# A change to a kernel

A Trainium2 kernel in raw Bass. Each change is traced through the code before it is run; then its result is given, and at the end why.

## The inputs

From the reference program:

~~~python
D_MODEL = 1024
BATCH = 1
SEQ = 512
DEPTH = 2
GRID_W = 64
CTX_LEN = 256
N_MOD = 9
D_FF = 2816
NORM_EPS = 1e-6
DN_HEADS = 4
DN_HEAD_DIM = 128
DN_WIDTH = DN_HEADS * DN_HEAD_DIM
DN_CHUNK = 64
SHORT_CONV = 5
DN_IN = 4 * DN_WIDTH + 4 * DN_HEADS
RW_HEADS = 8
RW_HEAD_DIM = 64
RW_WIDTH = RW_HEADS * RW_HEAD_DIM
DECAY_LORA = 64
ICLR_LORA = 64
GATE_LORA = 128
RW_GN_EPS = 64e-5
RW_IN = 3 * RW_WIDTH + 2 * DECAY_LORA + 2 * ICLR_LORA + GATE_LORA
MIX_WIDTH = DN_WIDTH + RW_WIDTH
N_IN = DN_IN + RW_IN
kernel_name = 'hybrid_deltanet_rwkv7_macaron_dit'
_drawn_inputs = setup_inputs
def setup_inputs(seed: int = 0) -> dict:
    key = jax.random.key(seed)
    ks = iter(jax.random.split(key, 32))
    nrm = lambda shape, scale: scale * jax.random.normal(next(ks), shape, jnp.float32)
    unif = lambda shape, lo, hi: jax.random.uniform(next(ks), shape, jnp.float32, lo, hi)
    dt = jnp.exp(unif((DEPTH, 2, DN_HEADS), math.log(1e-3), math.log(1e-1)))
    return {
        'x': nrm((BATCH, SEQ, D_MODEL), 1.0),
        'c': nrm((BATCH, D_MODEL), 1.0),
        'ctx': nrm((BATCH, CTX_LEN, D_MODEL), 1.0),
        'c_ctx': nrm((D_MODEL,), 1.0),
        'ada_w': nrm((DEPTH, D_MODEL, N_MOD * D_MODEL), D_MODEL ** -0.5),
        'ada_b': nrm((DEPTH, N_MOD * D_MODEL), 0.02),
        'norm_g': 1.0 + nrm((DEPTH, 3, D_MODEL), 0.05),
        'ffn_w13': nrm((DEPTH, 2, D_MODEL, 2 * D_FF), D_MODEL ** -0.5),
        'ffn_w2': nrm((DEPTH, 2, D_FF, D_MODEL), D_FF ** -0.5),
        'w_in': nrm((DEPTH, D_MODEL, N_IN), D_MODEL ** -0.5),
        'dn_conv': nrm((DEPTH, SHORT_CONV, 3 * DN_WIDTH), SHORT_CONV ** -0.5),
        'dn_a_log': jnp.log(unif((DEPTH, 2, DN_HEADS), 1.0, 16.0)),
        'dn_dt_bias': dt + jnp.log(-jnp.expm1(-dt)),
        'dn_norm': 1.0 + nrm((DEPTH, DN_HEAD_DIM), 0.05),
        'rw_mu': unif((DEPTH, 2, RW_IN), 0.0, 0.5),
        'rw_w0': unif((DEPTH, 2, RW_WIDTH), -5.5, -0.5),
        'rw_w2': nrm((DEPTH, 2, DECAY_LORA, RW_WIDTH), 0.1),
        'rw_a0': nrm((DEPTH, 2, RW_WIDTH), 0.1),
        'rw_a2': nrm((DEPTH, 2, ICLR_LORA, RW_WIDTH), 0.1),
        'rw_g2': nrm((DEPTH, GATE_LORA, RW_WIDTH), GATE_LORA ** -0.5),
        'rw_kk': 0.85 + nrm((DEPTH, RW_WIDTH), 0.05),
        'rw_ka': 1.0 + nrm((DEPTH, RW_WIDTH), 0.05),
        'rw_u': nrm((DEPTH, 2, RW_HEADS, RW_HEAD_DIM), 0.1),
        'rw_ln': jnp.stack([1.0 + nrm((DEPTH, RW_WIDTH), 0.05), nrm((DEPTH, RW_WIDTH), 0.01)], axis=1),
        'w_out': nrm((DEPTH, MIX_WIDTH, D_MODEL), MIX_WIDTH ** -0.5),
        'final_norm': 1.0 + nrm((D_MODEL,), 0.05),
    }
def setup_inputs(seed=0):
    import zlib
    import numpy as np
    out = dict(_drawn_inputs(seed))
    spreads = {}
    factors = {'rw_a0': 5.519, 'rw_u': 8.0}
    for name, (base, spread) in spreads.items():
        noise = np.random.default_rng([zlib.crc32(name.encode()), seed]).standard_normal(out[name].shape)
        drawn = base * np.exp(spread * noise) if base else spread * noise
        out[name] = jnp.asarray(drawn.astype(out[name].dtype))
    for name, factor in factors.items():
        out[name] = (out[name] * factor).astype(out[name].dtype)
    return out
~~~

## The kernel

This version passes the check below. Parts that the changes do not touch are left out, as marked.

~~~python
from contextlib import ExitStack
import concourse.bass as bass
from concourse import mybir
F32 = mybir.dt.float32
F32R = mybir.dt.float32r
ALU = mybir.AluOpType
ACT = mybir.ActivationFunctionType
P = 128
D_MODEL, SEQ, CTX, DEPTH, GRID_W = 1024, 512, 256, 2, 64
GRID_H = SEQ // GRID_W
T = CTX + SEQ
KT = D_MODEL // P
# ... lines 13 to 16 left out
DN_H, DN_W = 4, 512
# ... lines 18 to 21 left out
RW_CHUNKS = T // RW_C
# ... lines 23 to 28 left out
def build(nc, x, c, ctx, c_ctx, ada_w, ada_b, norm_g, ffn_w13, ffn_w2, w_in, dn_conv, dn_a_log, dn_dt_bias,
# ... lines 30 to 32 left out
    with es:
# ... lines 34 to 91 left out
        PS = es.enter_context(nc.psum_tensor("PS", [P, 8, 512], F32))
# ... lines 93 to 99 left out
        id_c = sb("id_c", [P, P // 2])
        upto_floor = sb("upto_floor", [P, P])
        HALVES = (slice(0, 64), slice(64, 128))
# ... lines 103 to 149 left out
        begc = region(sm + 288, 6, 8)
# ... lines 151 to 168 left out
        def bc(ap, axis, shape):
            return ap.unsqueeze(axis).broadcast_to(list(shape))
# ... lines 171 to 249 left out
        def pe_setup(pe):
# ... lines 251 to 258 left out
            for k in range(KT):
# ... lines 260 to 264 left out
                for t in range(6):
                    bank, at = (b, t * P) if t < 2 else (b + 1, (t - 2) * P)
# ... lines 267 to 413 left out
        RSTD = PS[:, 6:8, :].rearrange("p b c -> p (b c)")[:, CTX:]
# ... lines 415 to 464 left out
        def act_modulate(act, n, which, segs, y, split, split_weights, weights_first):
# ... lines 466 to 474 left out
            for k in range(KT):
                act.wait_ge(normed, KT * n + k + 1)
                for a0, w in segs:
                    s = 0 if a0 == 0 else 1
                    ins = nc.scalar.activation(y[:, k, a0:a0 + w], y[:, k, a0:a0 + w], ACT.Identity,
# ... lines 480 to 660 left out
        def act_ffn_norm(act, n, norm, which, segs):
# ... lines 662 to 666 left out
            for at, k in enumerate(K_ORDER):
                act.wait_ge(normed, KT * norm + at + 1)
                for a0, w in segs:
                    s = 0 if a0 == 0 else 1
                    ins = nc.scalar.activation(xn_ffn[:, k, a0:a0 + w], xn_ffn[:, k, a0:a0 + w], ACT.Identity,
# ... lines 672 to 801 left out
        def act_ffn(act, n, norm, segs):
# ... lines 803 to 806 left out
            def bank(f, r):
                return PS[:, 4 * (f % 2) + r, 0:half]
# ... lines 809 to 812 left out
            def first_out(f):
                piece_done(f, 1)
                sc.activation(temp(f, 0), bank(f, 0), ACT.Copy).then_inc(act_ready, 1)
# ... lines 816 to 821 left out
            def hidden_high(f, step):
                summed(f, step)
                sc.activation(hid_split[HI][:, tile_of(f), a:T], hid_flat[:, FF_MAX + tile_of(f), a:T],
                              ACT.Copy).then_inc(act_ready, 1)
            def x_high(i, step):
                act.wait_ge(combined, combined_of[n, 0] - SUMMED_X + step)
                raw = x3_raw if i == X_T3 else x_sums[:, i]
                sc.activation(x_split[HI][:, i, :, 0:half], raw[:, :, 0:half], ACT.Copy).then_inc(x_high_ready, 1)
# ... lines 830 to 845 left out
            def gates(f):
                piece_done(f, KH)
                sc.activation(temp(f, 0), bank(f, 0), ACT.Silu).then_inc(act_ready, 1)
                sc.activation(temp(f, 1), bank(f, 1), ACT.Silu).then_inc(act_ready, 1)
# ... lines 850 to 894 left out
        def dve_ffn(dve, n, norm, segs, which):
# ... lines 896 to 899 left out
            def bank(f, r):
                return PS[:, 4 * (f % 2) + r, 0:half]
# ... lines 902 to 940 left out
            def hidden_low(f):
                gated(f, 2 if lone(n) else 3 if whole(n, f) else 4)
                t = tile_of(f)
                v.tensor_tensor(hid_split[LO][:, t, a:T], hid_flat[:, FF_MAX + t, a:T], hid_split[HI][:, t, a:T].bitcast(F32),
                                ALU.subtract).then_inc(hidden_ready, 1)
            def sum_x():
# ... lines 947 to 949 left out
                combine(x_sums[:, X_T1, :, 0:half], y0[:, :, right], y0[:, :, left], ALU.subtract)
                combine(x3_raw[:, :, 0:half], y1[:, :, right], y0[:, :, right], ALU.subtract)
                dve.wait_ge(combined, sums + 1)
                combine(x_sums[:, X_T2, :, 0:half], y1[:, :, right], x_sums[:, X_T1, :, 0:half], ALU.subtract)
                dve.wait_ge(combined, sums + 3)
                combine(x_sums[:, X_T4, :, 0:half], y1[:, :, left], x_sums[:, X_T2, :, 0:half], ALU.subtract)
            def x_low(place, i):
                dve.wait_ge(x_high_ready, SPLIT_X[norm - 1] + KT + place + 1)
                raw = x3_raw if i == X_T3 else x_sums[:, i]
                v.tensor_tensor(x_split[LO][:, i, :, 0:half], raw[:, :, 0:half],
                                x_split[HI][:, i, :, 0:half].bitcast(F32), ALU.subtract).then_inc(x_low_ready, 1)
# ... lines 961 to 965 left out
            def add(part, k):
                dve.wait_ge(piece_used, piece_of[n, (part, 0)] + k + 1)
                for s, (a0, w) in enumerate(segs):
                    at = 0 if a0 == 0 else 1
                    c = (3 * which + 2) * KT + k
                    ins = v.scalar_tensor_tensor(h[:, k, a0:a0 + w], PS[:, 2 * (k % 2) + s, 0:w], mod[:, c, at:at + 1],
                                                 h[:, k, a0:a0 + w], ALU.mult, ALU.add)
                ins.then_inc(ffn_added, 1)
# ... lines 974 to 987 left out
            def products(f):
                gated(f, 1)
                combine(temp(f, UP_L), temp(f, GATE_L), bank(f, 2), ALU.mult)
                gated(f, 2)
                combine(temp(f, UP_R), temp(f, GATE_R), bank(f, 3), ALU.mult)
# ... lines 993 to 1048 left out
        def split_high(act, b, raw, pw=pw_split):
            nc.scalar.activation(pw[HI][:, b, :], raw.rearrange("p k c -> p (k c)"), ACT.Copy).then_inc(high_split, 1)
        def split_low(dve, b, raw, n, pw=pw_split):
            dve.wait_ge(high_split, n + 1)
            nc.vector.tensor_tensor(pw[LO][:, b, :], raw.rearrange("p k c -> p (k c)"),
                                    pw[HI][:, b, :].bitcast(F32), ALU.subtract).then_inc(low_split, 1)
# ... lines 1055 to 1086 left out
        def sp_proj_dn(sp, layer):
# ... lines 1088 to 1090 left out
            def load(place, b, t=None):
                sp.wait_ge(low_split, SPLIT0 + layer * SPLITS + place - 1)
                sp.dma_start(win_buf[:, b], w[:, :, bass.ds((place if t is None else t) * P, P)]).then_inc(win_landed[b], 16)
# ... lines 1094 to 1179 left out
        def act_proj_dn(act, layer):
# ... lines 1181 to 1190 left out
            def move(place):
                b = place % 2
                act.wait_ge(proj_summed, 2 + layer * PT + place + 1)
                nc.scalar.activation(pad[:, b, 2:2 + CTX], PS[:, 2 * b, 0:CTX], ACT.Copy)
                nc.scalar.activation(pad[:, b, 6 + CTX:6 + T], PS[:, 2 * b + 1, 0:SEQ], ACT.Copy).then_inc(proj_moved, 1)
# ... lines 1196 to 1221 left out
            nc.scalar.activation(ab_rows[:, 0:CTX], PS[0:16, 0, 0:CTX], ACT.Copy)
            nc.scalar.activation(ab_rows[:, CTX:T], PS[0:16, 1, 0:SEQ], ACT.Copy).then_inc(proj_moved, 1)
# ... lines 1224 to 1239 left out
            nc.scalar.activation(begc[:, :, :], gcum[:, :, :], ACT.Exp).then_inc(ab_act, 1)
# ... lines 1241 to 1244 left out
        def dve_proj_dn(dve, layer):
# ... lines 1246 to 1252 left out
            def convolve(i, b):
# ... lines 1254 to 1256 left out
                tap = lambda t: prm[:, layer, 1, bass.ds(B_CONV + t * 3 * NB + 2 * i + b, 1)]
# ... lines 1258 to 1268 left out
            def scale(u):
                dve.wait_ge(qk_spread, layer * 2 * NB + u + 1)
                q = qkv[:, u, :]
                if u < NB:
                    ins = v.scalar_tensor_tensor(q, q, P ** -0.5, RSTD, ALU.mult, ALU.mult)
                else:
                    ins = v.tensor_tensor(q, q, RSTD, ALU.mult)
                ins.then_inc(qk_scaled, 1)
# ... lines 1277 to 1296 left out
            v.tensor_tensor(t48a3, ag[:, :, :], bc(dn_rows[:, 1, :], 1, [P, 6, 8]), ALU.add).then_inc(ab_step, 1)
# ... lines 1298 to 1303 left out
            v.scalar_tensor_tensor(g_[:, :, :], t48a3, -1.0, bc(dn_rows[:, 0, :], 1, [P, 6, 8]),
# ... lines 1305 to 1311 left out
            v.tensor_tensor(begc[:, :, :], begc[:, :, :], bt[:, :, :], ALU.mult).then_inc(ab_step, 4)
# ... lines 1313 to 1317 left out
        NAMES = "KT QD VT UG EB DM DMT KTOK VTOK AT X Y S AV".split()
        dn = {name: [dnbuf(n, g) for g in range(2)] for n, name in enumerate(NAMES)}
        KTc, QD, VT, UG, EB, DM, DMT, KTOK, VTOK, AT, X, Y, S, AV = (dn[n] for n in NAMES)
        TD, QE = ([region(43776 + 1024 * n + 512 * g, DN_H, P) for g in range(2)] for n in range(2))
        ATTN = DM
        LEVELS_DN, LEVELS_RW = 7, 6
        XP, T6 = ([X[g].rearrange("p a b -> p (a b)")[:, 256 * n:256 * n + 256].rearrange("p (u t) -> p u t", u=DN_H)
                   for g in range(2)] for n in range(2))
        TP = [TD[g].rearrange("p a b -> p (a b)")[:, 0:128].rearrange("p (u t) -> p u t", u=DN_H) for g in range(2)]
        YP = [TD[g].rearrange("p a b -> p (a b)")[:, 256:512].rearrange("p (u t) -> p u t", u=DN_H) for g in range(2)]
        def even(t, l, axes="p u"):
            v = t.rearrange(f"{axes} (b s j) -> {axes} b s j", s=2, j=1 << l)
            return v[:, :, :, 0, :] if axes == "p u" else v[:, :, 0, :]
        def packed(t, l):
            return t.rearrange("p (u b j) -> p u b j", u=4, j=1 << l)
        def blocks(b, p=slice(0, P)):
            return PS[p, b, 0:256].rearrange("p (u t) -> p u t", u=DN_H)
        def level_mask(l):
            m = even(level[:, l, :], l, "p")
            return bc(m, 1, [P, 4, m.shape[1], m.shape[2]])
        STEPS = 6 + RW_CHUNKS
        XS = 6 * (LEVELS_DN - 1) + RW_CHUNKS * LEVELS_RW
        TS = XTS = XS - RW_CHUNKS
# ... lines 1341 to 1350 left out
        a_ready, attn_ready = dsem("a_ready"), dsem("attn_ready")
        at_turned, at_moved = dsem("at_turned"), dsem("at_moved")
        tx_summed, tx_masked, xd_summed, x_ready, x_turned, y_ready = (
            dsem("tx_summed"), dsem("tx_masked"), dsem("xd_summed"), dsem("x_ready"), dsem("x_turned"), dsem("y_ready"))
        ks_ready, r_ready, vn_summed, vn_ready, s_summed, o_summed = (
            dsem("ks_ready"), dsem("r_ready"), dsem("vn_summed"), dsem("vn_ready"), dsem("s_summed"), dsem("o_summed"))
        s_updated, o_added, x0_step = dsem("s_updated"), dsem("o_added"), dsem("x0_step")
        kst_ready, s_scaled, so_summed = dsem("kst_ready"), dsem("s_scaled"), sem("so_summed")
# ... lines 1359 to 1370 left out
        def pool_dn(pool, layer):
# ... lines 1372 to 1375 left out
            def step(first, a, w, i, last_used):
                it, own = STEPS * layer + first + i, 6 * layer + first + i
# ... lines 1378 to 1381 left out
                for g in range(2):
                    def chunk(part):
                        v = qkv[:, part * NB:(part + 1) * NB, a:a + w]
                        return v[:, :, bass.ds(i * DN_C if g == 0 else w - DN_C - i * DN_C, DN_C)]
                    def way(t):
                        return t if g == 0 else t[:, :, ::-1]
                    u = slice(g * DN_H, (g + 1) * DN_H)
                    used(gc_spread[g], own)
                    gp.tensor_tensor(UG[g], bc(upto_incl[:, :], 1, [P, DN_H, P]),
                                     bc(g_[:, bass.ds(first + i, 1), u].rearrange("p o u -> p (o u)"), 2, [P, DN_H, P]),
                                     ALU.mult).then_inc(ug_built[g], 1)
                    used(ks_ready[g], it)
# ... lines 1394 to 1397 left out
                for g in range(2):
                    used(vtok_ready[g], it)
                    part = qkv[:, 2 * NB:3 * NB, a:a + w][:, :, bass.ds(i * DN_C if g == 0 else w - DN_C - i * DN_C, DN_C)]
                    gp.tensor_copy(VT[g] if g == 0 else VT[g][:, :, ::-1], part).then_inc(v_built[g], 1)
                for g in range(2):
                    u = slice(g * DN_H, (g + 1) * DN_H)
                    row = lambda t: bc(t[:, bass.ds(first + i, 1), u].rearrange("p o u -> p (o u)"), 2, [P, DN_H, P])
                    pool.wait_ge(dm_ready[g], 2 * own + 1)
                    gp.tensor_tensor(DM[g], DM[g], row(bt), ALU.mult).then_inc(dm_weighted[g], 1)
                for g in range(2):
                    pool.wait_ge(x_ready[g], XS * layer + (LEVELS_DN - 1) * (first + i) + 1)
                for g in range(2):
                    pool.wait_ge(ktok_moved[g], it + 1)
                    pool.wait_ge(dm_ready[g], 2 * own + 2)
                    gp.tensor_tensor(KTOK[g], KTOK[g], DMT[g][:, :, P - 1:P].broadcast_to([P, DN_H, P]),
                                     ALU.mult).then_inc(k_decayed[g], 1)
                for g in range(2):
                    u = slice(g * DN_H, (g + 1) * DN_H)
                    row = lambda t: bc(t[:, bass.ds(first + i, 1), u].rearrange("p o u -> p (o u)"), 2, [P, DN_H, P])
                    pool.wait_ge(eb_ready[g], own + 1)
                    pool.wait_ge(q_built[g], it + 1)
                    used(o_summed[g], it)
                    gp.tensor_tensor(QE[g], QD[g], EB[g], ALU.mult).then_inc(q_decayed[g], 1)
                    pool.wait_ge(phase_done, 4)
                    pool.wait_ge(vtok_moved[g], it + 1)
                    gp.tensor_tensor(VTOK[g], VTOK[g], row(bt), ALU.mult).then_inc(v_weighted[g], 1)
            for first, steps, a, w in dn_loops(layer):
                if first == 0:
# ... lines 1426 to 1436 stand in the diff
                    pe.wait_ge(ug_built[g], it + 1)
                    pe.matmul(PS[:, 4 * g, :], ones[:, :], UG[g].rearrange("p a b -> p (a b)"),
                              start=True, stop=True).then_inc(gc_spread[g], 1)
            def turn(b, t):
                for u in range(DN_H):
                    mm = pe.transpose(PS[:, b, u * P:(u + 1) * P], t[:, u, :], ident[:, :])
                return mm
            def product(b, lhs, rhs, start=True, stop=True):
                for u in range(DN_H):
                    mm = pe.matmul(PS[:, b, u * P:(u + 1) * P], lhs[:, u, :], rhs[:, u, :],
                                   start=start and (stop or u == 0), stop=stop and (start or u == DN_H - 1))
                return mm
            spread_gates(STEPS * layer)
            for first, steps, a, w in dn_loops(layer):
                for i in range(steps):
                    it, own = STEPS * layer + first + i, 6 * layer + first + i
# ... lines 1453 to 1455 left out
                    for g in range(2):
                        pe.wait_ge(v_built[g], it + 1)
                        pe.wait_ge(eb_ready[g], own + 1)
                        pe.wait_ge(dd_ready[g], it + 1)
                        turn(4 * g, VT[g]).then_inc(vtok_ready[g], 1)
                    for g in range(2):
                        pe.wait_ge(s_updated[g], it + 2 * layer + 1)
                        pe.wait_ge(q_built[g], it + 1)
                        product(4 * g + 2, KTc[g], QD[g]).then_inc(kq_ready[g], 1)
                    for g in range(2):
                        pe.wait_ge(o_added[g], own + (layer + 1 if g == 0 else 1))
                        turn(4 * g + 3, KTc[g]).then_inc(ktok_ready[g], 1)
                    for g in range(2):
                        pe.wait_ge(ktok_moved[g], it + 1)
                        product(4 * g + 3, KTc[g], S[g]).then_inc(ks_ready[g], 1)
                    for g in range(2):
                        pe.wait_ge(a_ready[g], it + 1)
                        pe.wait_ge(vtok_moved[g], it + 1)
# ... lines 1474 to 1502 stand in the diff
                            mm = pe.matmul(blocks(4 * g + 1, hi)[:, u], AT[g][lo, u, hi], XP[g][lo, u, :], start=True, stop=True)
                        mm.then_inc(tx_summed[g], 1)
                    for g in range(2):
                        pe.wait_ge(kst_ready[g], own + 1)
                        pe.wait_ge(q_decayed[g], it + 1)
                        product(4 * g + 3, S[g], QE[g], stop=False).then_inc(so_summed, 1)
                    for g in range(2):
                        pe.wait_ge(tx_masked[g], ts + n)
                        pe.wait_ge(y_ready[g], yt + n)
                        for u in range(DN_H):
                            mm = pe.matmul(blocks(4 * g + 2, lo)[:, u], T6[g][hi, u, :], Y[g][hi, u, hi], start=True, stop=True)
                        mm.then_inc(xd_summed[g], 1)
                    if first + i < 5:
                        spread_gates(it + 1)
                    for g in range(2):
                        pe.wait_ge(y_ready[g], yt + n + 1)
                        pe.wait_ge(r_ready[g], it + 1)
                        product(4 * g + 1, Y[g], VTOK[g]).then_inc(vn_summed[g], 1)
                    for g in range(2):
                        pe.wait_ge(vn_ready[g], it + 1)
                        pe.wait_ge(k_decayed[g], own + 1)
                        product(4 * g + 2, KTOK[g], AV[g]).then_inc(s_summed[g], 1)
                        product(4 * g + 3, AV[g], ATTN[g], start=False).then_inc(o_summed[g], 1)
        def bank(b):
            return PS[:, b, :].rearrange("p (u t) -> p u t", u=4)
        def act_dn(act, layer):
            sc = nc.scalar
            n = LEVELS_DN - 1
            def decays(own, it=None):
                for g in range(2):
                    act.wait_ge(gc_spread[g], own + 1)
# ... lines 1534 to 1536 left out
                    sc.activation(EB[g], bank(4 * g), ACT.Exp).then_inc(eb_ready[g], 1)
            def step(first, a, w, i, last):
                    it, own = STEPS * layer + first + i, 6 * layer + first + i
                    for g in range(2):
                        act.wait_ge(dd_split[g], 2 * own + 2)
                        sc.activation(DM[g], DM[g], ACT.Exp, scale=-1.0).then_inc(dm_ready[g], 1)
                        sc.activation(DMT[g], DMT[g], ACT.Exp).then_inc(dm_ready[g], 1)
                    for g in range(2):
                        act.wait_ge(vtok_ready[g], it + 1)
                        sc.activation(VTOK[g], bank(4 * g), ACT.Copy).then_inc(vtok_moved[g], 1)
                    for g in range(2):
                        act.wait_ge(ktok_ready[g], it + 1)
                        sc.activation(KTOK[g], bank(4 * g + 3), ACT.Copy).then_inc(ktok_moved[g], 1)
                    for g in range(2):
                        act.wait_ge(at_turned[g], it + 1)
                        sc.activation(AT[g], bank(4 * g), ACT.Copy).then_inc(at_moved[g], 1)
                    for l in range(n):
                        for g in range(2):
                            act.wait_ge(x_turned[g], XTS * layer + n * (first + i) + l + 1)
                            if l > 0:
                                act.wait_ge(xd_summed[g], TS * layer + n * (first + i) + l)
                            if l < n - 1:
                                ins = sc.activation(YP[g], blocks(4 * g), ACT.Copy)
                            else:
                                for p in HALVES:
                                    ins = sc.activation(Y[g][p, :, p], blocks(4 * g, p), ACT.Copy)
                            ins.then_inc(y_ready[g], 1)
                    lo, hi = HALVES
                    for g in range(2):
                        act.wait_ge(xd_summed[g], TS * layer + n * (first + i) + n)
                        sc.activation(Y[g][lo, :, hi], blocks(4 * g + 2, lo), ACT.Copy).then_inc(y_ready[g], 1)
                    if not last:
                        decays(own + 1, it + 1)
                    for g in range(2):
                        act.wait_ge(vn_summed[g], it + 1)
                        sc.activation(AV[g], bank(4 * g + 1), ACT.Copy).then_inc(vn_ready[g], 1)
            decays(6 * layer)
            dn_walk(act, layer, step)
        def dve_dn(dve, layer):
            v = nc.vector
            n = LEVELS_DN - 1
            for g in range(2):
                v.memset(Y[g][HALVES[1], :, HALVES[0]], 0.0).then_inc(y_ready[g], 1)
            if layer == 0:
                dve.sem_inc(o_added[1], 1)
            def distances(g, c):
                it, own = STEPS * layer + c, 6 * layer + c
                u = slice(g * DN_H, (g + 1) * DN_H)
                dve.wait_ge(eb_ready[g], own + 1)
                v.tensor_tensor(AV[g], bank(4 * g), bc(gcum[:, bass.ds(c, 1), u].rearrange("p o u -> p (o u)"), 2, [P, DN_H, P]),
                                ALU.subtract).then_inc(dd_ready[g], 1)
                dve.wait_ge(dd_ready[g], it + 1)
                v.tensor_scalar(DM[g], AV[g], 0.0, None, ALU.max).then_inc(dd_split[g], 1)
                v.tensor_tensor(DMT[g], AV[g], bc(upto_floor[:, :], 1, [P, DN_H, P]), ALU.min).then_inc(dd_split[g], 1)
            def step(first, a, w, i, last):
                    it, own = STEPS * layer + first + i, 6 * layer + first + i
                    for g in range(2):
                        dve.wait_ge(dm_weighted[g], own + 1)
                        dve.wait_ge(kk_ready[g], it + 1)
                        v.tensor_tensor(DM[g], DM[g], bank(4 * g + 1), ALU.mult).then_inc(a_ready[g], 1)
                        dve.wait_ge(a_ready[g], it + 1)
                        for p in HALVES:
                            ins = v.tensor_tensor(XP[g][p], DM[g][p, :, p], bc(level[p, 0, :], 1, [P // 2, DN_H, P // 2]), ALU.mult)
                        ins.then_inc(x0_step[g], 1)
                        dve.wait_ge(x0_step[g], it + 1)
                        v.tensor_tensor(XP[g], bc(id_c[:, :], 1, [P, DN_H, P // 2]), XP[g], ALU.subtract).then_inc(x_ready[g], 1)
                    for g in range(2):
                        dve.wait_ge(dm_ready[g], 2 * own + 2)
                        dve.wait_ge(kq_ready[g], it + 1)
                        dve.wait_ge(at_turned[g], it + 1)
                        v.tensor_tensor(ATTN[g], DMT[g], bank(4 * g + 2), ALU.mult).then_inc(attn_ready[g], 1)
                    for l in range(1, n):
                        for g in range(2):
                            dve.wait_ge(tx_summed[g], TS * layer + n * (first + i) + l)
                            v.tensor_tensor(TP[g].rearrange("p u (b j) -> p u b j", j=1 << l), packed(PS[:, 4 * g + 1, 0:128], l),
                                            level_mask(l), ALU.mult).then_inc(tx_masked[g], 1)
                        for g in range(2):
                            dve.wait_ge(xd_summed[g], TS * layer + n * (first + i) + l)
                            dve.wait_ge(x_turned[g], XTS * layer + n * (first + i) + l)
                            x = even(XP[g], l)
                            v.tensor_tensor(x, x, packed(PS[:, 4 * g + 2, 0:128], l), ALU.subtract).then_inc(x_ready[g], 1)
                        if l == 1:
                            for g in range(2):
                                u = slice(g * DN_H, (g + 1) * DN_H)
                                row = lambda t: bc(t[:, bass.ds(first + i, 1), u].rearrange("p o u -> p (o u)"), 2, [P, DN_H, P])
                                dve.wait_ge(ks_ready[g], it + 1)
                                v.tensor_tensor(AV[g], bank(4 * g + 3), row(begc), ALU.mult).then_inc(kst_ready[g], 1)
                    for g in range(2):
                        hi = HALVES[1]
                        dve.wait_ge(tx_summed[g], TS * layer + n * (first + i) + n)
                        v.tensor_scalar(T6[g][hi], blocks(4 * g + 1, hi), -1.0, None, ALU.mult).then_inc(tx_masked[g], 1)
                    for g in range(2):
                        dve.wait_ge(v_weighted[g], own + 1)
                        dve.wait_ge(kst_ready[g], own + 1)
                        v.tensor_tensor(VTOK[g], VTOK[g], AV[g], ALU.subtract).then_inc(r_ready[g], 1)
                    for g in range(2):
                        dve.wait_ge(so_summed, 2 * own + g + 1)
                        v.tensor_tensor(S[g], S[g], EB[g][:, :, P - 1:P].broadcast_to([P, DN_H, P]), ALU.mult).then_inc(s_scaled[g], 1)
                    for g in range(2):
                        dve.wait_ge(o_summed[g], it + 1)
                        if not last:
                            distances(g, first + i + 1)
                    for g in range(2):
                        dve.wait_ge(s_scaled[g], it + 1)
                        v.tensor_tensor(S[g], S[g], bank(4 * g + 2), ALU.add).then_inc(s_updated[g], 1)
                    for g in range(2):
                        o = dn_o[:, :, a:a + w][:, :, bass.ds(i * DN_C if g == 0 else w - DN_C - i * DN_C, DN_C)]
                        new = bank(4 * g + 3) if g == 0 else bank(4 * g + 3)[:, :, ::-1]
                        dve.wait_ge(phase_done, 4)
                        dve.wait_ge(o_added[0], own + layer + 1)
                        dve.wait_ge(o_added[1], own + 1)
# ... lines 1648 to 1691 left out
        R_, K_, V_ = rproj[:, 0:NB], rproj[:, NB:2 * NB], rproj[:, 2 * NB:3 * NB]
# ... lines 1693 to 1698 left out
        def sp_proj_rw(sp, layer):
            w = w_in[layer].rearrange("(k p) n -> p k n", p=P)
            def load(i, b):
                sp.wait_ge(low_split, SPLIT0 + layer * SPLITS + DNB + 3 * i + b - 2)
                sp.dma_start(winr_buf[:, b], w[:, :, bass.ds((3 * i + b) * P + DN_IN, P)]).then_inc(winr_landed[b], 16)
# ... lines 1704 to 1738 left out
        def act_proj_rw(act, layer):
# ... lines 1740 to 1750 left out
            def move(i, last=False):
                for b in range(3):
# ... lines 1753 to 1760 left out
                    nc.scalar.activation(pad3[:, b, 1:1 + CTX], PS[:, 2 * b, 0:CTX], ACT.Copy)
                    nc.scalar.activation(pad3[:, b, 3 + CTX:3 + T].rearrange("p (c r) -> p r c", r=GRID_H),
                                         PS[:, 2 * b + 1, 0:SEQ].rearrange("p (r c) -> p r c", r=GRID_H),
                                         ACT.Copy).then_inc(rproj_moved, 1)
# ... lines 1765 to 1767 left out
        def dve_proj_rw(dve, layer):
# ... lines 1769 to 1776 left out
            def shift(i, last=False, heads={}):
                for b in range(3):
# ... lines 1779 to 1791 left out
                    v.tensor_scalar(shifted[:, 0:770], pad3[:, b, 1:771], drv[:, bass.ds(m, 1)], None,
                                    ALU.mult).then_inc(shift_step, 1)
                    dve.wait_ge(shift_step, 3 * n + 4)
                    v.scalar_tensor_tensor(shifted[:, 0:770], pad3[:, b, 0:770], prm[:, layer, 1, bass.ds(B_MU + m, 1)],
                                           shifted[:, 0:770], ALU.mult, ALU.add).then_inc(shift_step, 1)
                    dve.wait_ge(shift_step, 3 * n + 5)
                    for at, off, w in ((0, 0, CTX), (CTX, CTX + 2, SEQ)):
                        ins = v.scalar_tensor_tensor(rproj[:, bass.ds(m, 1), at:at + w].rearrange("p o w -> p (o w)"),
                                                     pad3[:, b, off + 2:off + 2 + w],
                                                     prm[:, layer, 1, bass.ds(B_MU + RB + m, 1)], shifted[:, off:off + w],
                                                     ALU.mult, ALU.add)
                    ins.then_inc(shift_step, 1)
# ... lines 1804 to 1814 left out
        BON = region(33792, NB, T)
# ... lines 1816 to 1837 left out
        def act_feat(act, layer):
# ... lines 1839 to 1842 left out
            def gates(j, d):
# ... lines 1844 to 1847 left out
                for s, (a, w) in enumerate(SEGS):
                    sc.activation(SG2[d][:, a:a + w], PS[:, 4 * d + s, 0:w], ACT.Sigmoid,
                                  bias=prm[:, layer, 1, B_W0 + d * NB + j:B_W0 + d * NB + j + 1])
                    ins = sc.activation(AA2[d][:, a:a + w], PS[:, 4 * d + 2 + s, 0:w], ACT.Sigmoid,
                                        bias=prm[:, layer, 1, B_A0 + d * NB + j:B_A0 + d * NB + j + 1])
                ins.then_inc(gates_ready, 1)
# ... lines 1854 to 1871 left out
            for j in range(NB):
# ... lines 1873 to 1882 left out
                sc.activation(BON[:, j, :], KD2[0], ACT.Copy, scale=prm[:, layer, 1, B_U + j:B_U + j + 1]).then_inc(fe_exp, 1)
                if j == 0:
# ... lines 1885 to 1887 left out
                    for i in range(NB):
                        if i >= 2:
                            act.wait_ge(kk_spread, K0(layer) + i - 1)
                        sc.activation(KK_WIDE[i % 2], bc(tok_heads[:, :, 2 * i:2 * i + 2], 3, [P, T // P, 2, P // 2]),
                                      ACT.Copy).then_inc(kk_squared, 1)
        def pe_feat(pe, layer):
            pe.wait_ge(lora_landed, 80 * (layer + 1))
            pe.wait_ge(lora_acted, layer + 1)
            def lora(j, d):
                if j > 0:
                    pe.wait_ge(gates_ready, 2 * (NB * layer + j - 1) + d + 1)
                rows = slice(64 * d, 64 * d + 64)
# ... lines 1900 to 1937 left out
        def dve_feat(dve, layer):
# ... lines 1939 to 1950 left out
            def keys(j, d):
# ... lines 1952 to 1954 left out
                now, before = (slice(1, RW_C), slice(0, RW_C - 1)) if d == 0 else (slice(0, RW_C - 1), slice(1, RW_C))
# ... lines 1956 to 1959 left out
                first = slice(0, 1) if d == 0 else slice(RW_C - 1, RW_C)
# ... lines 1961 to 1991 left out
            for j in range(NB):
                dve.wait_ge(bonus_summed, NB * layer + j + 1)
                for s, (a, w) in enumerate(SEGS):
                    ins = v.tensor_tensor(BON[:, j, a:a + w], PS[:, 2 * j + s, 0:w], V_[:, j, a:a + w], ALU.mult)
# ... lines 1996 to 2012 left out
        br_masked, kr_masked, kb_moved, v_moved, y0_step, y0_ready = (
            attn_ready, dd_ready, ktok_moved, vtok_moved, a_ready, at_moved)
        ks_summed, s_added = ks_ready, s_scaled
        def rw_counts(layer, c):
            it = STEPS * layer + 6 + c
            own = RW_CHUNKS * layer + c
            xs = XS * layer + 6 * (LEVELS_DN - 1) + LEVELS_RW * c
            ts = TS * layer + 6 * (LEVELS_DN - 1) + (LEVELS_RW - 1) * c
            xt = ts
            return it, own, xs, ts, xt
# ... lines 2023 to 2031 left out
        def pool_rw(pool, layer):
# ... lines 2033 to 2035 left out
            def chunk(c, q, at):
                it = rw_counts(layer, c)[0]
                for g in range(2):
                    cols = bass.ds(at[g] * D, D)
                    v_cols = V_[:, :, cols] if g == 0 else V_[:, :, bass.ds(T - D - at[1] * D, D)]
# ... lines 2041 to 2051 left out
        def pe_rw(pe, layer):
            n = LEVELS_RW
            def times(bank_, at, width, lhs, rhs):
                for u in range(NB):
                    for p in HALVES:
                        mm = pe.matmul(PS[p, bank_, at + u * width:at + (u + 1) * width], lhs(u)[p], rhs(u)[p],
                                       start=True, stop=True)
                return mm
            def turned(bank_, at, src):
                return times(bank_, at, D, lambda u: src[:, u, :], lambda u: id_c)
            def step(c, q, at, more):
                if c is not None:
                    it, own, xs, ts, xt = rw_counts(layer, c)
# ... lines 2065 to 2069 left out
                def state_on_keys():
                    for g in range(2):
# ... lines 2072 to 2074 left out
                        pe.wait_ge(y_moved[g], own + 1)
                        for u in range(NB):
                            for p in HALVES:
# ... lines 2078 to 2081 left out
                def new_values():
                    for g in range(2):
                        pe.wait_ge(r_ready[g], it + 1)
                        pe.wait_ge(y_ready[g], xt + Y_MORE * (layer + 1) + n - 1)
                        times(4 * g + 3, 0, D, lambda u: y[g][:, u, :], lambda u: R_T[g][:, u, :]).then_inc(vn_summed[g], 1)
                def state():
                    for g in range(2):
                        pe.wait_ge(vn_ready[g], it + 1)
                        pe.wait_ge(kb_moved[g], it + 1)
                        for u in range(NB):
                            for p in HALVES:
# ... lines 2093 to 2096 left out
                def output():
                    for g in range(2):
                        pe.wait_ge(s_added[g], it + 1)
                        for u in range(NB):
                            for p in HALVES:
# ... lines 2102 to 2106 left out
                def keys_on_b():
                    for g in range(2):
# ... lines 2109 to 2111 left out
                        times(4 * g + 2, 0, D, lambda u: kkr2[g][:, u, 0:D], lambda u: b2[g][:, u, :]).then_inc(a_summed[g], 1)
                def b_on_keys(g):
                    pe.wait_ge(r_copied[g], it2 + 1)
                    pe.wait_ge(x0_step[g], it2 + 1)
                    times(4 * g + 2, 0, 2 * D, lambda u: b2[g][:, u, :], lambda u: kkr2[g][:, u, :]).then_inc(br_summed[g], 1)
                def k_on_keys(g):
                    pe.wait_ge(k_copied[g], it2 + 1)
                    pe.wait_ge(br_masked[g], it2 + 1)
                    times(4 * g + 2, 0, 2 * D, lambda u: k2[g][:, u, :], lambda u: kkr2[g][:, u, :]).then_inc(kr_summed[g], 1)
# ... lines 2121 to 2129 left out
                def lower_times_x(l):
                    for g in range(2):
                        pe.wait_ge(x_ready[g], xs2 + l)
                        if l == 1:
                            pe.wait_ge(br_masked[g], it2 + 1)
                        for u in range(NB):
                            for p in HALVES:
                                mm = pe.matmul(PS[p, 4 * g, 0:128].rearrange("p (u b j) -> p u b j", u=NB, j=1 << l)[:, u],
                                               abr2[g][p, u, 0:D], even(XR[g][p, u, :], l, "p"), start=True, stop=True)
                        mm.then_inc(tx_summed[g], 1)
                def x_times_lower(l):
                    for g in range(2):
                        pe.wait_ge(tx_masked[g], ts2 + l)
                        if l == 1:
                            pe.wait_ge(y0_ready[g], it2 + 1)
                        else:
                            pe.wait_ge(y_ready[g], xt2 + Y_MORE * (layer + 1) + l - 1)
                        for u in range(NB):
                            for p in HALVES:
                                mm = pe.matmul(PS[p, 4 * g + 1, u * 32:(u + 1) * 32], y2[g][p, u, :], TR[g][p, u, :],
                                               start=True, stop=True)
                        mm.then_inc(xd_summed[g], 1)
                def turn_x(l):
                    for g in range(2):
                        pe.wait_ge(x_ready[g], xs2 + l + 1)
                        turned(4 * g + 1, 0, XR[g]).then_inc(x_turned[g], 1)
# ... lines 2156 to 2196 left out
        def act_rw(act, layer):
# ... lines 2198 to 2201 left out
            def step(c, q, at, more):
                if c is not None:
                    it, own, xs, ts, xt = rw_counts(layer, c)
# ... lines 2205 to 2207 left out
                def move_y(l):
                    for g in range(2):
                        act.wait_ge(x_turned[g], xt2 + l)
                        act.wait_ge(xd_summed[g], ts2 + l)
                        sc.activation(YR[r][g], half_bank(4 * g + 1), ACT.Copy).then_inc(y_ready[g], 1)
                if c is not None:
                    for g in range(2):
                        act.wait_ge(ks_summed[g], it + 1)
                        sc.activation(R_T[g], half_bank(4 * g + 3), ACT.Copy, scale=-1.0).then_inc(r_ready[g], 1)
                    for g in range(2):
                        act.wait_ge(vn_summed[g], it + 1)
                        sc.activation(U_T[g], half_bank(4 * g + 3), ACT.Copy).then_inc(vn_ready[g], 1)
                if more:
                    move_y(1)
                if c is not None:
                    for g in range(2):
                        act.wait_ge(o_summed[g], it + 1)
                        sc.activation(RP[g][:, :, bass.ds(at[g] * D, D)], half_bank(4 * g + 3), ACT.Copy).then_inc(y_moved[g], 1)
                if more:
                    move_y(2)
                    for g in range(2):
                        act.wait_ge(kb_turned[g], it2 + 1)
                        act.wait_ge(o_summed[g], it2 - 1)
                        sc.activation(KBT[r][g].rearrange("p s u t -> p (s u t)"), PS[:, 4 * g + 2, :], ACT.Copy).then_inc(kb_moved[g], 1)
                    move_y(3)
                    for g in range(2):
                        act.wait_ge(v_turned[g], it2 + 1)
                        sc.activation(VTK[r][g], half_bank(4 * g + 2), ACT.Copy).then_inc(v_moved[g], 1)
# ... lines 2236 to 2238 left out
        def dve_rw(dve, layer):
# ... lines 2240 to 2249 left out
            v.tensor_scalar(lower0_t[:, 1::2], id_c[:, 0::2], -1.0, None, ALU.mult).then_inc(masks_made, 1)
            dve.wait_ge(masks_made, 2 * layer + 2)
            def step(c, q, at, more):
                if c is not None:
                    it, own, xs, ts, xt = rw_counts(layer, c)
# ... lines 2255 to 2261 left out
                def mask_tx(l):
                    for g in range(2):
                        m = even(level_c[:, l - 1, :], l, "p")
                        dve.wait_ge(tx_summed[g], ts2 + l)
                        v.tensor_tensor(TR[g].rearrange("p u (b j) -> p u b j", j=1 << l),
                                        PS[:, 4 * g, 0:128].rearrange("p (u b j) -> p u b j", u=NB, j=1 << l),
                                        bc(m, 1, [P, NB, m.shape[1], m.shape[2]]), ALU.mult).then_inc(tx_masked[g], 1)
                def sub_xd(l):
                    for g in range(2):
                        x = even(XR[g], l)
                        dve.wait_ge(xd_summed[g], ts2 + l)
                        if l > 1:
                            dve.wait_ge(x_turned[g], xt2 + l - 1)
                        v.tensor_tensor(x, x, PS[:, 4 * g + 1, 0:128].rearrange("p (u b j) -> p u b j", u=NB, j=1 << l),
                                        ALU.subtract).then_inc(x_ready[g], 1)
# ... lines 2277 to 2287 left out
                if more:
                    for g in range(2):
                        dve.wait_ge(a_summed[g], it2 + 1)
                        dve.wait_ge(x_turned[g], xt2)
                        v.tensor_tensor(XR[g], half_bank(4 * g + 2), bc(lower0, 1, [P, NB, D]), ALU.mult).then_inc(x0_step[g], 1)
                    for g in range(2):
                        dve.wait_ge(x0_step[g], it2 + 1)
                        v.tensor_tensor(XR[g], XR[g], bc(id_c[:, :], 1, [P, NB, D]), ALU.add).then_inc(x_ready[g], 1)
# ... lines 2296 to 2432 left out
        def dve_out(dve, layer, segs):
# ... lines 2434 to 2442 left out
            def center(j):
                dve.wait_ge(go_step, d0 + ADDED[j])
                dve.wait_ge(go_summed, s0 + j + 1)
                for s, (at, w) in enumerate(SEGS):
                    ins = v.scalar_tensor_tensor(y[:, j, at:at + w], PS[:, 2 * j + s, 0:w], -1.0 / 64, y[:, j, at:at + w],
# ... lines 2448 to 2485 left out
            for t in range(KT):
# ... lines 2487 to 2489 left out
                for s, (a0, w) in enumerate(segs):
                    at = 0 if a0 == 0 else 1
                    hv, g = h[:, t, a0:a0 + w], mod[:, 5 * KT + t, at:at + 1]
                    ins = v.scalar_tensor_tensor(hv, PS[:, 2 * (t % 2) + s, 0:w], g, hv, ALU.mult, ALU.add)
# ... lines 2494 to 2679 left out
~~~

## The check

Each version is built for the chip and then run in the instruction-level simulator with its race detector on. The run must end, and the outputs must be finite and agree with the reference within bounds. A version can fail by a data race, a semaphore race, a deadlock, NaN or inf, wrong values, a read of memory that it has not written, or a refusal by the build. The simulator fills memory that was never written with NaN and refuses most reads of bytes that still belong to an earlier tile. The race detector takes semaphore waits and drains, with what follows from them, as order. Queue order serves between TensorE's matmuls and transposes, except in the row-tile case below; on another engine it does not order a compute instruction's write after an earlier compute instruction's read, whatever the distance. It also counts as data races, when nothing orders them, two engines on one PSUM bank and 32-partition quadrant, reads included; two matmuls from different row tiles of one tiling mode into one bank and quadrant; and two Pool instructions in which different Q7 cores both read or both write the same 16 partitions, the cores being counted from each operand's start partition. A wait on an engine's compute instruction covers its earlier compute instructions. Most reads of SBUF or PSUM bytes last written under another tensor's name are refused, padding included.

## Change 1, to the kernel above

~~~diff
--- before.py
+++ after.py
@@ -1426,11 +1426,14 @@
                     step(first, a, w, 0, False)
                 with pool.Fori(1 if first == 0 else 0, steps) as i:
                     step(first, a, w, i, True)
+        ACROSS = {0: HALVES[1], 64: HALVES[0]}
+        FOUR_TILES = [(u, p) for pair in ((0, 2), (1, 3)) for u in pair for p in HALVES]
+        def lands(u, p):
+            return p if u < 2 else ACROSS[p.start]
         def pe_dn(pe, layer):
-            def times(b, width, lhs, rhs):
-                for u in range(DN_H):
-                    for p in HALVES:
-                        mm = pe.matmul(PS[p, b, u * width:(u + 1) * width], lhs(u, p), rhs(u, p), start=True, stop=True)
+            def times(b, width, lhs, rhs, at=lands):
+                for u, p in FOUR_TILES:
+                    mm = pe.matmul(PS[at(u, p), b, u * width:(u + 1) * width], lhs(u, p), rhs(u, p), start=True, stop=True)
                 return mm
             def spread_gates(it):
                 for g in range(2):
@@ -1474,29 +1477,32 @@
                         turn(4 * g, DM[g]).then_inc(at_turned[g], 1)
                     n = LEVELS_DN - 1
                     xs, ts, yt = XS * layer + n * (first + i), TS * layer + n * (first + i), y_count(layer, first + i)
-                    for l in range(n):
-                        if l > 0:
-                            for g in range(2):
-                                c = 4 * g
-                                pe.wait_ge(x_ready[g], xs + l)
-                                for u in range(DN_H):
-                                    for p in HALVES:
-                                        mm = pe.matmul(packed(PS[p, c + 1, 0:128], l)[:, u], AT[g][p, u, p],
-                                                       even(XP[g][p, u, :], l, "p"), start=True, stop=True)
-                                mm.then_inc(tx_summed[g], 1)
-                            for g in range(2):
-                                c = 4 * g
-                                pe.wait_ge(tx_masked[g], ts + l)
-                                pe.wait_ge(y_ready[g], yt + l)
-                                if l == 1:
-                                    pe.wait_ge(attn_ready[g], it + 1)
-                                times(c + 2, 32, lambda u, p: YP[g][p, u, :], lambda u, p: TP[g][p, u, :]).then_inc(xd_summed[g], 1)
+                    def turn_x(g, l):
+                        pe.wait_ge(x_ready[g], xs + l + 1)
+                        if l == 0:
+                            pe.wait_ge(at_moved[g], it + 1)
+                        times(4 * g, 64, lambda u, p: XP[g][p, u, :], lambda u, p: id_c[p],
+                              at=lands if l < n - 1 else lambda u, p: p).then_inc(x_turned[g], 1)
+                    def lower_times_x(g, l):
+                        pe.wait_ge(x_ready[g], xs + l)
+                        for u, p in FOUR_TILES:
+                            mm = pe.matmul(packed(PS[lands(u, p), 4 * g + 1, 0:128], l)[:, u], AT[g][p, u, p],
+                                           even(XP[g][p, u, :], l, "p"), start=True, stop=True)
+                        mm.then_inc(tx_summed[g], 1)
+                    def x_times_lower(g, l):
+                        pe.wait_ge(tx_masked[g], ts + l)
+                        pe.wait_ge(y_ready[g], yt + l)
+                        if l == 1:
+                            pe.wait_ge(attn_ready[g], it + 1)
+                        times(4 * g + 2, 32, lambda u, p: YP[g][p, u, :], lambda u, p: TP[g][p, u, :]).then_inc(xd_summed[g], 1)
+                    for l in range(1, n):
                         for g in range(2):
-                            c = 4 * g
-                            pe.wait_ge(x_ready[g], xs + l + 1)
-                            if l == 0:
-                                pe.wait_ge(at_moved[g], it + 1)
-                            times(c, 64, lambda u, p: XP[g][p, u, :], lambda u, p: id_c[p]).then_inc(x_turned[g], 1)
+                            turn_x(g, l - 1)
+                            lower_times_x(g, l)
+                        for g in range(2):
+                            x_times_lower(g, l)
+                    for g in range(2):
+                        turn_x(g, n - 1)
                     lo, hi = HALVES
                     for g in range(2):
                         for u in range(DN_H):
~~~

### Trace

1. Inventory, in diff order.
 - Hunk 1: adds `ACROSS`, `FOUR_TILES` and `lands`. `times` in `pe_dn` gains `at=lands`, so the output partitions may differ from the operand partitions, and the order of (u, p) changes.
 - Hunk 2: the level loop becomes `turn_x`, `lower_times_x` and `x_times_lower`. Banks 4g, 4g+1 and 4g+2 are touched. Semaphores are `x_ready`, `at_moved`, `x_turned`, `tx_summed`, `tx_masked`, `y_ready`, `attn_ready` and `xd_summed`. The order across g changes, and the last turn passes `lambda u, p: p`.

2. `FOUR_TILES` by hand: pair (0,2) gives (0,lo), (0,hi), (2,lo), (2,hi); pair (1,3) gives (1,lo), (1,hi), (3,lo), (3,hi). These are eight distinct entries, the same set as before. `lands` gives lo→lo and hi→hi for u = 0, 1, and lo→hi, hi→lo for u = 2, 3. `ACROSS[p.start]` has keys 0 and 64, which are the starts in `HALVES`, so every lookup succeeds.

3. Are the values still right when heads 2 and 3 cross? Take u=2 at level l.
 - `turn_x` contracts `XP[g][p,2,:]` with `id_c[p]` and leaves the transpose of half p in partitions of the other half q.
 - ACT copies the whole `blocks(4 * g)` into `YP[g]`, so `YP[q,2]` holds half p.
 - `lower_times_x` contracts `AT[g][p,2,p]` with the even columns of `XP[g][p,2,:]` into q of bank 4g+1, and DVE masks it into `TP[q,2]`.
 - `x_times_lower` at operand half q multiplies `YP[q,2]` with `TP[q,2]`, both of half p, and lands at the other half of q, which is p. DVE subtracts bank 4g+2 from `XP` at matching partitions.
 The two crossings cancel. `level_mask(l)` is applied at crossed partitions, so both halves of `level` must agree; the lines that fill `level` are left out, and nothing is concluded from them.

4. The last turn, l = n-1 = 5, uses `at` = p. ACT then copies `Y[g][p, :, p]` from `blocks(4 * g, p)`, which needs uncrossed halves. The condition `l < n - 1` selects that, so `Y` gets the right blocks.

5. Are the operands legal? Each contraction has `lhs` and `rhs` on the same 64 partitions, and outputs start at partition 0 or 64. A crossed tile such as rows 64, columns 0 is the form the kernel already uses in `blocks(4 * g + 2, lo)` from `T6[g][hi, u, :]`. The Trainium skill's tensor engine page takes the row tile from the operands' start partition and the column tile from the output's, so (64,0) and (0,64) are proper tiles.

6. Could the new order deadlock? First trip, l=1: `turn_x(0,0)` waits `x_ready[0]` >= xs+1 and `at_moved[0]` >= it+1; `lower_times_x(0,1)` waits xs+1; then the same for g=1. DVE produces these `x_ready` values from its work before the level loop, and ACT's `at_moved` follows `at_turned`, issued earlier on PE. `x_times_lower(g,1)` waits `tx_masked` ts+1, which DVE gives after `tx_summed`, and `y_ready` yt+1, which ACT gives after `x_turned` 1. Middle trip, l=3: `turn_x(g,2)` waits xs+3, which DVE gives after `xd_summed` level 2 and `x_turned` level 2, both already issued. After the loop, `turn_x(g,5)` waits xs+6, given by the l=5 subtraction. Increments per chunk stay 6 for `x_turned`, and 5 plus the later one for `tx_summed` and `xd_summed`. No cycle appears.

7. Reuse against ACT and DVE. `turn_x(g,l)` overwrites bank 4g, which ACT read for level l-1; `x_times_lower(g,l)` ahead of it waited `y_ready` yt+l, covering that read. `lower_times_x(g,l+1)` overwrites bank 4g+1 after `tx_masked` ts+l. `x_times_lower(g,l+1)` overwrites bank 4g+2 after `x_ready` xs+l+1, which is DVE's subtraction. For l=1 the `attn_ready` wait remains, so the kq product in bank 4g+2 has been read. `AT` reads follow the `at_moved` wait in `turn_x(g,0)`. No wait was dropped.

8. Do two PE matmuls of one call meet in one bank and quadrant? First call, `turn_x(0,0)`, bank 0:
 - (0,lo): rows 0-63, output `PS[0:64, 0, 0:64]`, row tile 0.
 - (0,hi): rows 64-127, output `PS[64:128, 0, 0:64]`, row tile 64.
 - (2,lo): rows 0-63, output `PS[64:128, 0, 128:192]`, row tile 0.
 - (2,hi): rows 64-127, output `PS[0:64, 0, 128:192]`, row tile 64.
 So (0,lo) and (2,hi) write quadrants 0 and 1 of bank 0 from row tiles 0 and 64, and (0,hi) with (2,lo) do so in quadrants 2 and 3. Columns are disjoint, but the Trainium skill's PSUM page says that different row tiles may not access one bank at the same time, that software must synchronise them, and that such writes into one bank and quadrant raise the collision even though the bytes differ.

9. Does something order them? Inside `times` the loop has only `pe.matmul`; the single `then_inc(x_turned[g], 1)` hangs on the last one and no `wait_ge` lies between. PE queue order does not serve across row tiles under the check. In the old code row tile 0 wrote only partitions 0-63 and row tile 64 only 64-127 here, so no quadrant was shared. Nothing closes the suspicion.

10. The remaining places: `lower_times_x` does the same in bank 4g+1 and `x_times_lower` in bank 4g+2, with 32 columns per head. The last turn keeps `p` and does not mix. The later crossing into `blocks(4 * g + 1, hi)` comes after the `tx_masked` waits, and the one into `blocks(4 * g + 2, lo)` waits `tx_masked` ts+n after DVE's work, so those are ordered.

11. Weighing. The arithmetic, counts and reuse hold. The conflict of step 8 occurs on every schedule, in the first chunk of layer 0 at the first `turn_x(0, 0)`, before any wrong value could reach an output. The forecast is a data race: matmuls of row tiles 0 and 64 unordered in one PSUM bank and quadrant.

Verdict before the run: it fails with a data race (chance of passing: 4 in 100).

### Result

The version failed with a data race.

~~~text
PsumBankConflict: PSUM bank conflict (core 0): PE WRITE(PS) and the earlier PE WRITE(PS) both use PSUM bank 0, partitions 64-95, and nothing orders them: the earlier instruction is PE instruction #4159 and engine PE is only synchronized with PE instructions through #4153. PSUM collision: two Tensor Engine matmuls from different row tiles (stationary operands at SBUF partitions 64 and 0, tiling mode 64x64) write the same PSUM bank quadrant (partitions 64-127 and 64-127) without ordering. The PE array runs different row tiles of one tiling mode concurrently; on trn2 this is NRT error 1004 (PSUM_COLLISION) at 4 or more fp32 columns per matmul and silently wrong sums at 1-2 columns.
Prior Instruction I-7240 :  PE Matmult out=[dt.float32@PS_set+262144:[[4096, 64], [1, 64]]] in=[dt.float32@id_c_set+4096:[[64, 64], [1, 64]], dt.float32@arena_set+3216384:[[49664, 64], [1, 64]]] start_tensor_calc=True stop_tensor_calc=True tile_size=(64, 64) tile_position=(64, 64) 
Current Instruction I-7241 :  PE Matmult out=[dt.float32@PS_set+262272:[[4096, 64], [1, 64]]] in=[dt.float32@id_c_set:[[64, 64], [1, 64]], dt.float32@arena_set+38016:[[49664, 64], [1, 64]]] start_tensor_calc=True stop_tensor_calc=True tile_size=(64, 64) tile_position=(0, 64) 
~~~

## Trying a fix

Step 8 found it: in `turn_x(0, 0)`, bank 0, (0,hi) is I-7240 at tile (64, 64) and (2,lo) is I-7241 at (0, 64), both on partitions 64-127. `lands` must cross by `g`, whose banks are separate, also in `lower_times_x` and `x_times_lower`.

~~~diff
--- before.py
+++ after.py
@@ -1429,10 +1429,10 @@
         ACROSS = {0: HALVES[1], 64: HALVES[0]}
         FOUR_TILES = [(u, p) for pair in ((0, 2), (1, 3)) for u in pair for p in HALVES]
-        def lands(u, p):
-            return p if u < 2 else ACROSS[p.start]
+        def lands(g, p):
+            return p if g == 0 else ACROSS[p.start]
         def pe_dn(pe, layer):
             def times(b, width, lhs, rhs, at=lands):
                 for u, p in FOUR_TILES:
-                    mm = pe.matmul(PS[at(u, p), b, u * width:(u + 1) * width], lhs(u, p), rhs(u, p), start=True, stop=True)
+                    mm = pe.matmul(PS[at(b // 4, p), b, u * width:(u + 1) * width], lhs(u, p), rhs(u, p), start=True, stop=True)
                 return mm
             def spread_gates(it):
@@ -1487,5 +1487,5 @@
                         pe.wait_ge(x_ready[g], xs + l)
                         for u, p in FOUR_TILES:
-                            mm = pe.matmul(packed(PS[lands(u, p), 4 * g + 1, 0:128], l)[:, u], AT[g][p, u, p],
+                            mm = pe.matmul(packed(PS[lands(g, p), 4 * g + 1, 0:128], l)[:, u], AT[g][p, u, p],
                                            even(XP[g][p, u, :], l, "p"), start=True, stop=True)
                         mm.then_inc(tx_summed[g], 1)
~~~

Each call now gives every bank quadrant one row tile: `g` 0 stays straight, `g` 1 crosses, so all four tile positions remain in use. The last `turn_x(1, 5)` goes back to straight in bank 4, after the `y_ready` wait that covers `turn_x(1, 4)`. Both crossings still cancel for all heads of `g` 1. The remaining risk is `level`, whose halves must likely agree; counts and waits are unchanged. Chance of passing: 88 in 100.

The patched version passed the check.

The run confirms that the patched calls pass the check, though not on a chip. It is a cure: `b // 4` in `times` is `g`, so within each call the two row tiles write different partition halves. It gives up the four tile positions inside one call; each call now uses two, and the head pairs in `FOUR_TILES` no longer matter. Crossing by `g` is one way to keep the row tiles apart, not, as "must" has it, the only one. The try rests on the left-out lines that fill `level`; the values support its guess about them but do not show those lines. No edit was tested alone.

## Why change 1 failed

The rule is in the message and in the Trainium skill's PSUM page: matmuls of different row tiles of one tiling mode may not use one bank and quadrant unsynchronised, even at disjoint columns. Before the change, every output half in these calls equalled its operand half, so each quadrant of a bank saw one row tile. A chip would be harmed too: the turn writes 64 columns per matmul, above the 4 from which that page reports error 1004.

The trace in hindsight. Steps 8 and 9 decided it: they list the four tiles, find "(0,hi) with (2,lo)" in quadrants 2 and 3, and see no wait inside `times`. The (0,lo) with (2,hi) pair of step 8 is the same fault; the message does not name it, and the repair removes it as well.

The counts in steps 6 and 7 hold: six turns per chunk, and `x_ready` reaches xs + 6 with the increment before the level loop and the five subtractions in it.

Step 3 left open whether both halves of `level` agree, since its lines are left out. The patched version crosses all four heads of `g` 1 under `level_mask(l)` and agrees with the reference within its bounds, which supports that they do.

To carry over. When a change lets TensorE matmuls land in partitions other than those of their operands, list row tile, bank and quadrant for every matmul and compare all pairs with no wait between them, not only consecutive ones: (0,lo) and (2,hi) are three apart. Two row tiles of one tiling mode meeting in one bank and quadrant need a wait or an explicit drain between them, unless they are kept apart, for example by moving them to separate banks or separate quadrants; disjoint columns do not help.
